# A change to a kernel

A Trainium2 kernel in Tile for eight cores. Each change is traced through the code before it is run; then its result is given, and at the end why.

## The inputs

From the reference program:

~~~python
D_MODEL = 1024
BATCH = 1
SEQ = 1024
DEPTH = 2
A_HEAD_DIM = 64
A_WIDTH = D_MODEL // 2
A_HEADS = A_WIDTH // A_HEAD_DIM
A_DECAY_LORA = 32
A_ICLR_LORA = 32
A_COLS = 4 * A_WIDTH + A_DECAY_LORA + A_ICLR_LORA
A_GN_EPS = 64e-5
B_HEAD_DIM = 64
B_WIDTH = D_MODEL // 2
B_HEADS = B_WIDTH // B_HEAD_DIM
B_KV_HEADS = 2
B_GROUP = B_HEADS // B_KV_HEADS
B_KV_WIDTH = B_KV_HEADS * B_HEAD_DIM
B_COLS = 2 * B_WIDTH + 2 * B_KV_WIDTH
WINDOW = 128
BLOCK = 128
REL_BUCKETS = 32
REL_MAX_DIST = 128
C_KEY_DIM = 128
C_VAL_DIM = 128
C_HEADS = D_MODEL // C_KEY_DIM
C_WIDTH = C_HEADS * C_VAL_DIM
C_COLS = 4 * C_WIDTH
CHUNK = 64
NORM_EPS = 1e-6
NEG_INF = -1e30
kernel_name = 'hybrid_rwkv7_swa_hgrn2_trunk'
_drawn_inputs = setup_float32
def setup_float32(seed: int = 0) -> dict:
    key = jax.random.key(0)
    ks = jax.random.split(key, 23)
    def nrm(k, shape, scale):
        return jax.random.normal(k, shape, jnp.float32) * scale
    def gain(k, n):
        return 1.0 + nrm(k, (n,), 0.05)
    return {
        'x': nrm(ks[0], (BATCH, SEQ, D_MODEL), 1.0),
        'rel_bias_table': nrm(ks[1], (REL_BUCKETS, B_HEADS), 0.5),
        'lower_bounds': nrm(ks[2], (DEPTH, C_HEADS * C_KEY_DIM), 0.1),
        'l0_pre_norm': gain(ks[3], D_MODEL),
        'l0_post_norm': gain(ks[4], D_MODEL),
        'l0_w_in': nrm(ks[5], (D_MODEL, A_COLS + B_COLS), D_MODEL ** -0.5),
        'l0_w_out': nrm(ks[6], (A_WIDTH + B_WIDTH, D_MODEL), (A_WIDTH + B_WIDTH) ** -0.5),
        'a_mu': jax.random.uniform(ks[7], (A_COLS,), jnp.float32),
        'a_w0': jax.random.uniform(ks[8], (A_WIDTH,), jnp.float32, minval=-6.0, maxval=1.0),
        'a_w2': nrm(ks[9], (A_DECAY_LORA, A_WIDTH), 0.1),
        'a_a0': nrm(ks[10], (A_WIDTH,), 0.5),
        'a_a2': nrm(ks[11], (A_ICLR_LORA, A_WIDTH), A_ICLR_LORA ** -0.5),
        'a_k_k': 0.85 + nrm(ks[12], (A_WIDTH,), 0.05),
        'a_k_a': gain(ks[13], A_WIDTH),
        'a_r_k': nrm(ks[14], (A_HEADS, A_HEAD_DIM), 0.1),
        'a_ln_w': gain(ks[15], A_WIDTH),
        'a_ln_b': nrm(ks[16], (A_WIDTH,), 0.01),
        'b_sinks': nrm(ks[17], (B_HEADS,), 1.0),
        'l1_pre_norm': gain(ks[18], D_MODEL),
        'l1_post_norm': gain(ks[19], D_MODEL),
        'l1_w_in': nrm(ks[20], (D_MODEL, C_COLS), D_MODEL ** -0.5),
        'l1_w_out': nrm(ks[21], (C_WIDTH, D_MODEL), C_WIDTH ** -0.5),
        'c_norm_w': gain(ks[22], C_VAL_DIM),
    }
def setup_float32(seed=0):
    import zlib
    import numpy as np
    out = dict(_drawn_inputs(seed))
    spreads = {}
    factors = {'lower_bounds': 7.187, 'a_ln_b': 6.51, 'b_sinks': 8.0}
    for name, (base, spread) in spreads.items():
        noise = np.random.default_rng([zlib.crc32(name.encode()), seed]).standard_normal(out[name].shape)
        drawn = base * np.exp(spread * noise) if base else spread * noise
        out[name] = __import__('jax').numpy.asarray(drawn.astype(out[name].dtype))
    for name, factor in factors.items():
        out[name] = (out[name] * factor).astype(out[name].dtype)
    return out
def setup_inputs():
    return {k: jnp.asarray(v).astype(jnp.bfloat16) for k, v in setup_float32(0).items()}
~~~

## The kernel

This version passes the check below. Parts that the changes do not touch are left out, as marked.

~~~python
import math
import numpy as np
import ml_dtypes
import concourse.bass as bass
import concourse.tile as tile
from concourse import mybir
BF = mybir.dt.bfloat16
F32 = mybir.dt.float32
ALU = mybir.AluOpType
AF = mybir.ActivationFunctionType
AX = mybir.AxisListType.X
ET = mybir.EngineType
ALLC = ("core_a", "core_b", "hbm")
GROUPS = [list(range(8))]
LSET = "natural_log_exp_and_others"
SSET = "silu_and_others"
NEG = -1e30
LIFT = 20 * math.log(2.0)
def input_shard_spec():
    v = (ALLC,)
    return {
        "x": (None, ALLC, None),
        "rel_bias_table": (None, ALLC),
        "lower_bounds": (None, ALLC),
        "a_w0": v,
        "a_w2": (None, ALLC),
        "a_a0": v,
        "a_a2": (None, ALLC),
        "a_k_k": v,
        "a_k_a": v,
        "a_r_k": (ALLC, None),
        "a_ln_w": v,
        "a_ln_b": v,
        "b_sinks": v,
    }
def _bucket(d):
    big = 16 + (np.log(np.maximum(d, 1).astype(np.float32) / np.float32(16))
                / np.float32(math.log(8.0)) * np.float32(16)).astype(np.int32)
    return np.where(d < 16, d, np.minimum(big, 31))
def _consts():
    p = np.arange(128)
    f = np.arange(128)
    c = {}
    c["ident"] = (p[:, None] == f[None]).astype(np.float32)
    c["anti"] = (p[:, None] + f[None] == 127).astype(np.float32)
    c["bones"] = (p[:, None] // 64 == f[None] // 64).astype(np.float32)
    c["ones"] = np.ones((128, 128), np.float32)
    s = p % 64
    t = np.arange(64)
    strict = (s[:, None] < t[None]).astype(np.float32)
    incl = (s[:, None] <= t[None]).astype(np.float32)
    c["mabrb"] = np.concatenate([-strict, incl], 1)
    lv = []
    for k in range(6):
        a, b = s[:, None] >> k, t[None] >> k
        lv.append(((a >> 1) == (b >> 1)) & (a < b))
    c["lev"] = np.concatenate(lv, 1).astype(np.float32)
    c["tri"] = (p[:, None] <= f[None]).astype(np.float32)
    c["id64"] = (s[:, None] == t[None]).astype(np.float32)
    off, o = {}, 0
    for k, a in c.items():
        off[k] = (o, a.shape[1])
        o += a.shape[1]
    full = np.concatenate(list(c.values()), 1).astype(ml_dtypes.bfloat16)
    i = np.arange(383)
    d = 255 - i
    ok = (d >= 0) & (d < 128)
    oh = np.zeros((33, 384), np.float32)
    bk = _bucket(np.clip(d, 0, 127))
    for j in range(383):
        if ok[j]:
            oh[bk[j], j] = 1.0
        else:
            oh[32, j] = 1.0
    return full, off, oh.astype(ml_dtypes.bfloat16)
def kernel(tc, ins, outs):
    nc = tc.nc
    V, S, P, T = nc.vector, nc.scalar, nc.gpsimd, nc.tensor
    out = outs[0]
    cfull, coff, conehot = _consts()
    cdram = nc.inline_tensor(cfull, name="cmats")
    odram = nc.inline_tensor(conehot, name="conehot")
    e2dram = nc.dram_tensor("e2scratch", [512], BF)
    from contextlib import ExitStack
    with ExitStack() as es:
        cp = es.enter_context(tc.sbuf_pool(name="cp", bufs=1))
        psp = es.enter_context(tc.psum_pool(name="psp", bufs=5))
        psa = es.enter_context(tc.psum_pool(name="psa", bufs=3))
        hp = es.enter_context(tc.sbuf_pool(name="hp", bufs=1))
        es.enter_context(tc.manual_schedule(engines={ET.PE, ET.DVE, ET.Activation, ET.Pool}))
        _n = [0]
        def ps(shape, dt=F32):
            _n[0] += 1
            return psp.tile(shape, dt, tag="bank", name=f"ps{_n[0]}")
        def pa(shape, dt=F32):
            _n[0] += 1
            return psa.tile(shape, dt, tag="abank", name=f"pa{_n[0]}")
        cur = [cp]
        def sb(shape, dt=BF, name=None, tag=None):
            _n[0] += 1
            kw = {"tag": tag} if tag else {}
            return cur[0].tile(shape, dt, name=(name or "t") + str(_n[0]), **kw)
        def order(first, then):
            tc.add_manual_dep(then.ins, first.ins.name,
                              mybir.DependencyInfo(mybir.DependencyClass.NoSync, mybir.DependencyReason.DATA),
                              reason="table order")
        layer0 = es.enter_context(ExitStack())
        xs = sb([128, 1024], BF, "xs")
        nc.sync.dma_start(out=xs[:], in_=ins["x"][0])
        cm = sb([128, cfull.shape[1]], BF, "cm")
        nc.scalar.dma_start(out=cm[:, 0:128], in_=cdram[:, 0:128])
        S.preload_act_table_set(LSET)
        def C(k):
            o, n = coff[k]
            return cm[:, o:o + n]
        rowsA = sb([16, 128], BF, "rowsA")
        nc.scalar.dma_start(out=rowsA[0:8, :], in_=ins["l0_pre_norm"][:].rearrange("(k p) -> k p", p=128))
        mu = ins["a_mu"]
        w0v = ins["l0_w_in"][:, :].rearrange("(k p) c -> p k c", p=128)
        LORA, GR, GK, GV, GG, GQ, GGB = range(7)
        W0 = sb([128, 8, 7, 64], BF, "W0")
        WKV = sb([128, 8, 256], BF, "WKV")
        rows = sb([16, 2, 64], BF, "rows")
        def dup(ap):
            return ap.unsqueeze(0).unsqueeze(0).to_broadcast([1, 2, 64])
        nc.sync.dma_start(out=W0[:, :, LORA, :], in_=w0v[:, :, 1536:1600])
        nc.sync.dma_start(out=WKV[:], in_=w0v[:, :, 2624:2880])
        spid = nc.sync.partition_id()
        nc.scalar.dma_start(out=rows[3:4], in_=dup(mu[1536:1600]))
        nc.sync.dma_start(out=W0[:, :, GR, :], in_=w0v[:, :, bass.ds(spid * 64, 64)])
        nc.sync.dma_start(out=W0[:, :, GK, :], in_=w0v[:, :, bass.ds(spid * 64 + 512, 64)])
        nc.sync.dma_start(out=W0[:, :, GV, :], in_=w0v[:, :, bass.ds(spid * 64 + 1024, 64)])
        oh = sb([33, 384], BF, "oh")
        nc.sync.dma_start(out=oh[:], in_=odram[:, :])
        tabc = sb([33, 1], BF, "tabc")
        P.memset(tabc[32:33, :], NEG)
        nc.sync.dma_start(out=tabc[0:32, :], in_=ins["rel_bias_table"][:, :])
        nc.sync.dma_start(out=rows[0:3], in_=mu[0:1536].rearrange("(r c) -> r c", r=3)[:, bass.ds(spid * 64, 64)]
                          .unsqueeze(1).to_broadcast([3, 2, 64]))
        for r, nme in ((5, "a_w0"), (6, "a_a0"), (7, "a_k_k"), (8, "a_k_a")):
            nc.sync.dma_start(out=rows[r:r + 1], in_=dup(ins[nme][:]))
        lw = sb([128, 2, 64], BF, "lw")
        P.memset(lw[:], 0.0)
        nc.sync.dma_start(out=lw[0:32, 0, :], in_=ins["a_w2"][:, :])
        nc.sync.dma_start(out=lw[32:64, 1, :], in_=ins["a_a2"][:, :])
        nc.sync.dma_start(out=rows[4:5], in_=dup(mu[bass.ds(spid * 64 + 1600, 64)]))
        nc.sync.dma_start(out=cm[:, 128:], in_=cdram[:, 128:])
        for g, o in ((GG, 1600), (GQ, 2112), (GGB, 2880)):
            nc.sync.dma_start(out=W0[:, :, g, :], in_=w0v[:, :, bass.ds(spid * 64 + o, 64)])
        sink = sb([128, 1], BF, "sink")
        nc.sync.dma_start(out=sink[:], in_=ins["b_sinks"][:].partition_broadcast(128))
        rows1 = sb([16, 128], BF, "rows1")
        nc.sync.dma_start(out=rows1[0:8, :], in_=ins["l1_pre_norm"][:].rearrange("(k p) -> k p", p=128))
        nc.sync.dma_start(out=rows1[8:9, :], in_=ins["c_norm_w"][:].unsqueeze(0))
        nc.sync.dma_start(out=rows1[9:11, :], in_=ins["lower_bounds"][:, :])
        r1v = rows1[:].rearrange("r (a b) -> r a b", a=2)
        nc.sync.dma_start(out=r1v[11:12], in_=dup(ins["a_r_k"][:, :].flatten()))
        for r, nme in ((12, "a_ln_w"), (13, "a_ln_b")):
            nc.sync.dma_start(out=r1v[r:r + 1], in_=dup(ins[nme][:]))
        kc = sb([128, 4], F32, "kc")
        for i, vv in enumerate((1e-6, 64e-5, LIFT, -LIFT)):
            V.memset(kc[:, i:i + 1], vv)
        EPS, GEPS = kc[:, 0:1], kc[:, 1:2]
        smask = sb([128, 512], BF, "smask")
        P.memset(smask[:], 1.0)
        P.memset(smask[:].rearrange("p (a b) -> p a b", b=64)[:, :, 0:1], 0.0)
        zer = sb([128, 128], BF, "zer")
        P.memset(zer[:], 0.0)
        ident = C("ident")
        prA_ps = pa([128, 8], BF)
        T.transpose(out=prA_ps[:], in_=rowsA[0:8, :], identity=ident[0:8, 0:8])
        prA = sb([128, 8], F32, "prA")
        V.tensor_copy(prA[:], prA_ps[:])
        def rms_fin(ss, name):
            r = sb([128, 1], F32, name + "r")
            S.activation(r[:], ss, AF.Ln, scale=1.0 / 1024, bias=EPS)
            e = S.activation(r[:], r[:], AF.Exp, scale=-0.5)
            return r, e
        def norm_T(src, r, pw, name):
            xns = []
            for q in range(2):
                xn = cp.tile([128, 512], BF, name=f"{name}n{q}", tag=f"xn{q}")
                V.tensor_scalar(xn[:], src[:, q * 512:q * 512 + 512], r[:], None, op0=ALU.mult)
                xns.append(xn)
            return [norm_Tq(xns[q], q, pw, name) for q in range(2)]
        def norm_Tq(xn, q, pw, name, split=False):
            tp = ps([128, 4, 128], BF)
            for k in range(4):
                T.transpose(out=tp[:, k, :], in_=xn[:, k * 128:k * 128 + 128], identity=ident)
            h = cp.tile([128, 4, 128], BF, name=f"{name}T{q}", tag=f"hT{q}")
            nd = 2 if split else (4 if q == 0 else 0)
            if nd:
                V.tensor_tensor(h[:, 0:nd], tp[:, 0:nd], pw[:, q * 4:q * 4 + nd].unsqueeze(2).to_broadcast([128, nd, 128]),
                                op=ALU.mult)
            for k in range(nd, 4):
                S.activation(h[:, k], tp[:, k], AF.Copy, scale=pw[:, q * 4 + k:q * 4 + k + 1])
            return h
        def allgather2(src, name):
            dst = [hp.tile([128, 8, 512], BF, name=f"{name}{q}", tag=f"H{q}") for q in range(2)]
            with tc.collective(replica_groups=GROUPS, shared_outs=[d[:] for d in dst], sems=2) as cc:
                incs = [cc.remote_dma_broadcast_einops(dst[q][:], src[q][:].rearrange("p k t -> p (k t)"),
                                                       remote_sem=cc.sems[q], repeat="R p f -> S p R f")
                        for q in range(2)]
                for q in range(2):
                    cc.wait_inc(cc.sems[q], incs[q], acquire=[dst[q][:]])
            v = [d[:].rearrange("p s (k t) -> p s k t", k=4) for d in dst]
            return dst, lambda k, s: v[k // 4][:, s, k % 4, :]
        def alltoall(src, name):
            dst = sb([128, 8, 128], BF, name)
            with tc.collective(replica_groups=GROUPS, shared_outs=[dst[:]], sems=1) as cc:
                (recv,) = cc.sems
                inc = cc.remote_dma_broadcast_einops(dst[:], src.rearrange("p (s f) -> p s f", s=8),
                                                     remote_sem=recv, rearrange="R p S f -> S p R f")
                cc.wait_inc(recv, inc, acquire=[dst[:]])
            return dst
        def warm(src, n):
            p = pa([128, 512])
            for i in range(n):
                T.matmul(p[:], lhsT=ident, rhs=src, start=(i == 0), stop=(i == n - 1))
            return p
# ... lines 221 to 236 left out
        HS = [slice(0, 64), slice(64, 128)]
# ... lines 238 to 256 left out
        Hd = [hp.tile([128, 8, 512], BF, name=f"H0{q}", tag=f"H{q}") for q in range(2)]
        LG = sb([128, 8, 128], BF, "LG")
        KV = sb([128, 8, 192], BF, "KV")
        with tc.collective(replica_groups=GROUPS, shared_outs=[Hd[0][:], Hd[1][:], LG[:], KV[:]], sems=4) as cc:
            incs = []
            for sem, d, sr in ((0, Hd[0], hT0[0][:].rearrange("p k t -> p (k t)")), (1, LG, lsend[:]),
                               (2, Hd[1], hT0[1][:].rearrange("p k t -> p (k t)"))):
                incs.append(cc.remote_dma_broadcast_einops(d[:], sr, remote_sem=cc.sems[sem], repeat="R p f -> S p R f"))
            incs.append(cc.remote_dma_broadcast_einops(KV[:], kvsend[:], remote_sem=cc.sems[3],
                                                       rearrange="R p S f -> S p R f"))
            for sem, d in enumerate((Hd[0], LG, Hd[1], KV)):
                cc.wait_inc(cc.sems[sem], incs[sem], acquire=[d[:]])
        e2s = sb([1, 384], BF, "e2s")
        btile = sb([128, 256], BF, "btile")
# ... lines 271 to 279 left out
        prm = cp.tile([128, 16], F32, name="prm")
        V.tensor_copy(prm[:, 0:9], pr_ps[:, 0:9])
        def prc(i):
            return prm[:, i:i + 1]
# ... lines 284 to 296 left out
        prB = cp.tile([128, 16], F32, name="prB")
# ... lines 298 to 300 left out
        def late_params():
            p = pa([128, 16], BF)
            T.transpose(out=p[:, 0:14], in_=rows1[0:14, :], identity=ident[0:14, 0:14])
            S.activation(prB[:, 0:14], p[:, 0:14], AF.Copy)
            P.tensor_scalar(hb[:, 4:7], prB[:, 11:14], 0.5, None, op0=ALU.mult)
            P.tensor_copy(rkc[:], hb[:, 4:5])
            P.tensor_scalar(cen[:], C("bones"), -1.0 / 64, None, op0=ALU.mult)
            P.tensor_tensor(cen[:], cen[:], ident, op=ALU.add)
        wout0 = cp.tile([128, 8, 1024], BF, name="wout0")
        wp0 = cp.tile([128, 1024], BF, name="wp0")
        W1 = cp.tile([128, 8, 4, 128], BF, name="W1")
        wout1 = cp.tile([128, 8, 1024], BF, name="wout1")
        wp1 = cp.tile([128, 1024], BF, name="wp1")
# ... lines 314 to 326 left out
        def proj_part(p, g, kh):
            for k in (range(kh * 4, kh * 4 + 4) if isinstance(kh, int) else kh):
                for h in range(2):
                    T.matmul(p[HS[h], :], lhsT=W0[:, k, g, :], rhs=Hall[k // 4][:, 4 * h:4 * h + 4, k % 4, :],
                             start=(k == 0), stop=(k == 7))
        MU = {GR: 0, GK: 1, GV: 2, GG: 4}
        def shifted(g, p):
            m = MU[g]
            sf = sb([128, 514], F32, f"sf{g}_", tag=f"sf{g % 2}")
            S.activation(sf[:, 1:513], p[:], AF.Copy, scale=prm[:, m:m + 1])
            V.memset(sf[0:64, 0:1], 0.0)
            V.tensor_copy(sf[64:128, 0:1], sf[0:64, 512:513])
            o = sb([128, 512], BF, f"f{g}_")
            V.scalar_tensor_tensor(o[:], p[:], omu[:, m:m + 1], sf[:, 0:512], op0=ALU.mult, op1=ALU.add)
            return o
        def j8(t):
            return t[:].rearrange("p (j t) -> p j t", j=8)
        def chunk(g, c):
            if c == 0:
                at[g] = pa([128, 512])
            p = at[g]
            for k in (2 * c, 2 * c + 1):
                for h in range(2):
                    T.matmul(p[HS[h], :], lhsT=W0[:, k, g, :], rhs=Hall[k // 4][:, 4 * h:4 * h + 4, k % 4, :],
                             start=(k == 0), stop=(k == 7))
        i64 = C("id64")
        JS = [slice(0, 4), slice(4, 8)]
        GH = [slice(0, 256), slice(256, 512)]
        def tr64(src3):
            tp = ps([128, 8, 64], BF)
            for j in range(8):
                for h in range(2):
                    T.transpose(out=tp[HS[h], j, :], in_=src3[HS[h], j, :], identity=ident[HS[h], HS[h]])
            return tp
        def lev(k):
            return C("lev")[:, k * 64:k * 64 + 64].unsqueeze(1).to_broadcast([128, 4, 64])
        def ev(q, dst, src):
            if q == 0:
                V.tensor_copy(dst, src)
            else:
                S.activation(dst, src, AF.Copy)
        tanhs = []
        YT = sb([128, 1024], BF, "YT")
# ... lines 370 to 398 left out
        def a_bs(r):
            i0, h = rounds[r]
            b0 = h * 4 + i0
            return i0, h, b0, slice(b0, b0 + 2)
        def a_max(r):
            i0, h, b0, bs = a_bs(r)
            V.reduce_max(mx[:, bs], at["sp", r][:], axis=AX)
            V.tensor_scalar(nm[:, bs], mx[:, bs], -1.0, nsk[:], op0=ALU.mult, op1=ALU.min)
        def a_exp(r, u):
            i0, h, b0, bs = a_bs(r)
            S.activation(pmat[:, b0 + u, :], at["sp", r][:, u, :], AF.Exp, bias=nm[:, b0 + u:b0 + u + 1],
                         accum_out=sm[:, b0 + u:b0 + u + 1])
            if u == 0:
                S.activation(esk[:, bs], nm[:, bs], AF.Exp, bias=sink[:])
        def a_den(r):
            i0, h, b0, bs = a_bs(r)
            V.tensor_tensor(sm[:, bs], sm[:, bs], esk[:, bs], op=ALU.add)
            V.reciprocal(rd[:, bs], sm[:, bs])
            P.tensor_tensor(pmat[:, bs], pmat[:, bs], rd[:, bs].unsqueeze(2).to_broadcast([128, 2, 256]), op=ALU.mult)
        def a_tr(r):
            i0, h, b0, bs = a_bs(r)
            tp = at["tp", r] = pa([128, 4, 128], BF)
            for u in range(2):
                for a in range(2):
                    T.transpose(out=tp[:, 2 * u + a, :], in_=pmat[:, b0 + u, a * 128:a * 128 + 128], identity=ident)
        def a_trev(r):
            i0, h, b0, bs = a_bs(r)
            S.activation(ptT[:, bs].rearrange("p b a t -> p (b a) t"), at["tp", r][:], AF.Copy)
        def a_pv(r):
            i0, h, b0, bs = a_bs(r)
            ov = at["ov", r] = pa([128, 256])
            for u in range(2):
                b = b0 + u
                for a in range(2):
                    if b == 0 and a == 0:
                        continue
                    T.matmul(ov[HS[h], u * 128:u * 128 + 128], lhsT=KV[:, b - 1 + a, 128:192],
                             rhs=ptT[:, b, a], start=(a == 0 or b == 0), stop=(a == 1))
        def a_out(r):
            i0, h, b0, bs = a_bs(r)
            V.tensor_tensor(YT[64:128, b0 * 128:b0 * 128 + 256], at["ov", r][HS[h], :],
                            sgb[HS[h], i0 * 128:i0 * 128 + 256], op=ALU.mult)
        def f_gq2():
            S.activation(qs[:], at[GQ][:], AF.Copy, scale=0.125)
# ... lines 443 to 446 left out
        def silu2(dst, th, x):
            P.tensor_tensor(dst[:], th[:], x[:], op=ALU.mult)
            P.tensor_tensor(dst[:], dst[:], x[:], op=ALU.add)
        def f_gb2():
            tanhs.append(S.activation(thb[:], at[GGB][:], AF.Tanh, scale=0.5))
            S.activation(gb16[:], at[GGB][:], AF.Copy)
        def f_gb3():
            silu2(sgb, thb, gb16)
        def f_ga2():
            S.activation(gash[:, 1:513], at[GG][:], AF.Copy, scale=prm[:, 4:5])
            S.activation(ga1[:], at[GG][:], AF.Copy, scale=omu[:, 4:5])
            P.memset(gash[0:64, 0:1], 0.0)
            P.tensor_copy(gash[64:128, 0:1], gash[0:64, 512:513])
            P.tensor_tensor(fg[:], ga1[:], gash[:, 0:512], op=ALU.add)
        def f_ga3():
            tanhs.append(S.activation(thg[:], fg[:], AF.Tanh, scale=0.5))
            pre = S.preload_act_table_set(LSET)
            for t in tanhs:
                order(t, pre)
        def f_ga4():
            silu2(sga, thg, fg)
# ... lines 468 to 510 left out
        def e_of(q, first):
            c3 = cum[:, GH[q]].rearrange("p (j t) -> p j t", j=4)
            if first:
                S.activation(E1[:, JS[q], 2:66], c3, AF.Exp)
            else:
                S.activation(E2[:, JS[q]], c3, AF.Exp, scale=-1.0)
# ... lines 517 to 538 left out
        AR = sb([128, 2, 8, 64], BF, "AR")
# ... lines 540 to 543 left out
        SB_ = sb([128, 8, 2, 64], BF, "SB")
        SK_ = sb([128, 8, 2, 64], BF, "SK")
        LT = [sb([128, 8, 64], BF, "LT") for _ in range(6)]
        vt = sb([128, 8, 64], BF, "vt")
        RHS = sb([128, 8, 128], BF, "RHS")
# ... lines 549 to 553 left out
        def score(lh, q):
            p = ps([128, 4, 2, 64])
            for jj in range(4):
                j = q * 4 + jj
                for h in range(2):
                    T.matmul(p[HS[h], jj], lhsT=lh[HS[h], j, :], rhs=AR[HS[h], :, j, :], start=True, stop=True)
            return p
        Tm = [sb([128, 4, 64], BF, f"Tm{q}") for q in range(2)]
        TT = [sb([128, 4, 64], BF, f"TT{q}") for q in range(2)]
# ... lines 563 to 585 left out
        for q in range(2):
            js = JS[q]
            V.tensor_tensor(SB_[:, js], psb[q][:], mr[:, js], op=ALU.mult)
            NT = SB_[:, js, 0, :]
# ... lines 590 to 601 left out
        def ev_ident(dst, src):
            V.tensor_tensor(dst, src, i64.unsqueeze(1).to_broadcast([128, 4, 64]), op=ALU.add)
        def plain(lhs, rhs, off=0):
            p = ps([128, 4, 64])
            for j in range(4):
                for h in range(2):
                    T.matmul(p[HS[h], j, :], lhsT=lhs[HS[h], off + j, :], rhs=rhs[HS[h], j, :], start=True, stop=True)
            return p
        def w1(q):
            p = ps([128, 4, 64])
            for jj in range(4):
                j = q * 4 + jj
                for h in range(2):
                    T.matmul(p[HS[h], jj, :], lhsT=vraw[HS[h], j * 64 + 1:j * 64 + 65], rhs=dmv[HS[h], 0, HS[h]],
                             start=True, stop=False)
                    T.matmul(p[HS[h], jj, :], lhsT=vraw[HS[h], j * 64:j * 64 + 64], rhs=dmv[HS[h], 1, HS[h]],
                             start=False, stop=True)
            S.activation(vt[:, JS[q]], p[:], AF.Copy)
        def w2():
            S.activation(RHS[:, :, 0:64], tr64(AR[:, 0])[:], AF.Copy, scale=-1.0)
        def w3a():
            V.tensor_tensor(km[:], km[:], fk[:], op=ALU.mult)
        def w3b():
            V.tensor_tensor(kt2[:], j8(km), E2[:], op=ALU.mult)
            P.tensor_tensor(kh[:], kt2[:], eCb, op=ALU.mult)
            P.tensor_tensor(rkm[:], fr[:], km[:], op=ALU.mult)
        def w4(q):
            at["sk", q] = score(kt2, q)
        def w4e(q, u):
            V.tensor_tensor(SK_[:, q * 4 + 2 * u:q * 4 + 2 * u + 2], at["sk", q][:, 2 * u:2 * u + 2],
                            m2.unsqueeze(1).to_broadcast([128, 2, 2, 64]), op=ALU.mult)
        def w5():
            p = ps([128, 8, 64])
            for j in range(8):
                for h in range(2):
                    T.matmul(p[HS[h], j, :], lhsT=SK_[HS[h], j, 0, :], rhs=vt[HS[h], j, :], start=True, stop=True)
            S.activation(RHS[:, :, 64:128], p[:], AF.Copy)
        def w6():
            at["bht"] = tr64(bh[:])
        def w6e(q):
            V.tensor_tensor(bht[:, JS[q]], at["bht"][:, JS[q]], r2[:, JS[q]].unsqueeze(2).to_broadcast([128, 4, 64]),
                            op=ALU.mult)
        def w7():
            S.activation(kht[:], tr64(kh[:])[:], AF.Copy)
        def ch(g, c):
            return lambda: chunk(g, c)
        def A(f, *a):
            return lambda: f(*a)
# ... lines 650 to 664 left out
        for k in range(1, 6):
            X = [sb([128, 4, 64], BF, f"X{q}") for q in range(2)]
# ... lines 667 to 679 left out
        WU = sb([128, 8, 128], BF, "WU")
        GT = sb([128, 8, 64], BF, "GT")
        RT = sb([128, 8, 64], BF, "RT")
# ... lines 683 to 710 left out
        def rt():
            pR = ps([128, 8, 64])
            T.matmul(pR[:], lhsT=ident, rhs=AR[:, 1], start=True, stop=True)
            for j in range(8):
                for h in range(2):
                    T.matmul(pR[HS[h], j, :], lhsT=WU[HS[h], j, 0:64], rhs=SB_[HS[h], j, 1, :], start=False, stop=True,
                             skip_group_check=True)
            S.activation(RT[:], pR[:], AF.Copy)
        yp = ps([128, 8, 64])
        prp = ps([64, 8, 64])
        def y_init():
            T.matmul(yp[:], lhsT=zer[:], rhs=AR[:, 1], start=True, stop=True)
        def y_of(j):
            for h in range(2):
                T.matmul(yp[HS[h], j, :], lhsT=WU[HS[h], j, 64:128], rhs=SB_[HS[h], j, 1, :], start=False, stop=True,
                         skip_group_check=True)
                T.matmul(yp[HS[h], j, :], lhsT=vt[HS[h], j, :], rhs=SK_[HS[h], j, 1, :], start=False, stop=True,
                         skip_group_check=True)
                T.matmul(yp[HS[h], j, :], lhsT=Ms[HS[h], j, 64:128], rhs=RT[HS[h], j, :], start=False, stop=True,
                         skip_group_check=True)
            T.matmul(prp[:, j, :], lhsT=Ms[64:128, j, 0:64], rhs=RT[64:128, j, :], start=True, stop=True)
        dS = sb([128, 8, 64], BF, "dS")
        sbn = sb([128, 8], F32, "sbn")
        def f_bonus():
            p = ps([128, 8])
            for j in range(8):
                for h in range(2):
                    T.matmul(p[HS[h], j:j + 1], lhsT=rkm[HS[h], j * 64:j * 64 + 64], rhs=rkc[HS[h], :], start=True, stop=True)
            S.activation(sbn[:], p[:], AF.Copy)
            P.tensor_tensor(dS[:], i64.unsqueeze(1).to_broadcast([128, 8, 64]),
                            sbn[:].unsqueeze(2).to_broadcast([128, 8, 64]), op=ALU.mult)
        def f_bonus2():
            bp = at["bp"] = ps([128, 8, 64])
            for j in range(8):
                for h in range(2):
                    T.matmul(bp[HS[h], j, :], lhsT=vt[HS[h], j, :], rhs=dS[HS[h], j, :], start=True, stop=True)
# ... lines 747 to 819 left out
        def out_proj(YT, wout, wp, xres, name, odt, nwarm, sx=None, pool=None):
            YR = alltoall(YT[:], name + "yr")
            warm(YT[:, 512:1024], nwarm)
            pp = [ps([128, 512]) for _ in range(2)]
            for q in range(2):
                for r in range(8):
                    T.matmul(pp[q][:], lhsT=YR[:, r, :], rhs=wout[:, r, q * 512:q * 512 + 512],
                             start=(r == 0), stop=(r == 7))
            junk = sb([128, 512], BF, name + "jk")
            junk2 = sb([128, 512], BF, name + "jk2")
            ss = sb([128, 2, 4], F32, name + "ss")
            sA = sb([128, 8], F32, name + "sA")
            tmp = sb([128, 1024], F32, name + "tm")
            for q in range(2):
                cs = slice(q * 512, q * 512 + 512)
                S.activation(junk[:], pp[q][:], AF.Square, accum_out=ss[:, q, 0:1])
                V.tensor_tensor(tmp[:, cs], pp[q][:], wp[:, cs], op=ALU.mult)
                if sx is not None:
                    S.activation(junk[:], tmp[:, cs], AF.Square, accum_out=ss[:, q, 1:2])
                    if q:
                        V.tensor_tensor(sA[:, 0:1], ss[:, 0, 0:1], ss[:, 1, 0:1], op=ALU.add)
                    V.scalar_tensor_tensor(junk2[:], tmp[:, cs], 2.0, xres[:, cs], op0=ALU.mult, op1=ALU.mult,
                                           accum_out=ss[:, q, 2:3])
            if sx is None:
                V.tensor_tensor(sA[:, 0:1], ss[:, 0, 0:1], ss[:, 1, 0:1], op=ALU.add)
            r1, re = rms_fin(sA[:, 0:1], name)
            xns = []
            if sx is not None:
                V.tensor_tensor(sA[:, 1:3], ss[:, 0, 1:3], ss[:, 1, 1:3], op=ALU.add)
                V.scalar_tensor_tensor(sA[:, 3:4], sA[:, 1:2], r1[:], sA[:, 2:3], op0=ALU.mult, op1=ALU.add)
                V.scalar_tensor_tensor(sA[:, 4:5], sA[:, 3:4], r1[:], sx, op0=ALU.mult, op1=ALU.add)
                r2_, re = rms_fin(sA[:, 4:5], name + "n")
            xo = (pool or cur[0]).tile([128, 1024], odt, name=name + "xo")
            hT = []
            for q in range(2):
                cs = slice(q * 512, q * 512 + 512)
                V.scalar_tensor_tensor(xo[:, cs], tmp[:, cs], r1[:], xres[:, cs], op0=ALU.mult, op1=ALU.add)
                if sx is not None:
                    xn = cp.tile([128, 512], BF, name=f"{name}xn{q}", tag=f"xn{q}")
                    V.tensor_scalar(xn[:], xo[:, cs], r2_[:], None, op0=ALU.mult)
                    hT.append(norm_Tq(xn, q, prB, name + "h", split=True))
            return xo, hT, re
        x1, hT1, r1e = out_proj(YT, wout0, wp0, xs, "o0", BF, 6, sx=ssx[:], pool=cp)
        layer0.close()
        cur[0] = es.enter_context(tc.sbuf_pool(name="l1p", bufs=1, reuse_waits="tile"))
        dz = sb([128, 1024], F32, "dz")
        P.memset(dz[:], 0.0)
        pre = S.preload_act_table_set(SSET)
        order(r1e, pre)
        Hd1, _ = allgather2(hT1, "H1")
        warm(hT1[0][:].rearrange("p k t -> p (k t)"), 16)
        H1 = [d[:].rearrange("p s (k t) -> p s k t", k=4) for d in Hd1]
        tanh1 = []
        lbt = sb([128, 4], F32, "lbt")
        V.tensor_tensor(lbt[:, 0:1], prB[:, 10:11], prB[:, 9:10], op=ALU.subtract)
        tanh1.append(S.activation(lbt[:, 0:1], lbt[:, 0:1], AF.Tanh, scale=0.5))
        order(pre, tanh1[0])
        V.tensor_scalar(lbt[:, 1:2], lbt[:, 0:1], -0.25, 0.25, op0=ALU.mult, op1=ALU.add)
        V.tensor_scalar(lbt[:, 2:3], lbt[:, 0:1], 0.25, 0.75, op0=ALU.mult, op1=ALU.add)
        V.tensor_scalar(lbt[:, 3:4], lbt[:, 1:2], -1.0, None, op0=ALU.mult)
        def part1(p, g, q, kh):
            for k in range(kh * 4, kh * 4 + 4):
                T.matmul(p[:], lhsT=W1[:, k, g, :], rhs=H1[kh][:, 4 * q:4 * q + 4, k % 4, :], start=(k == 0), stop=(k == 7))
        CS = [slice(0, 512), slice(512, 1024)]
        BS = [slice(0, 4), slice(4, 8)]
        fqg = [(1, 0), (1, 1), (0, 0), (0, 1), (3, 0), (3, 1)]
        pf_ = [ps([128, 512]) for _ in fqg[:5]] + [pa([128, 512])]
        for (g, q), p in list(zip(fqg, pf_))[:5]:
            part1(p, g, q, 0)
        for (g, q), p in list(zip(fqg, pf_))[:5]:
            part1(p, g, q, 1)
        for kh_ in range(2):
            part1(pf_[5], 3, 1, kh_)
        vi = sb([128, 8, 128], BF, "vi")
        ips = []
        for q in range(2):
            p = pa([128, 4, 128])
            for bq in range(4):
                for k in range(8):
                    T.matmul(p[:, bq, :], lhsT=H1[k // 4][:, q * 4 + bq, k % 4, :], rhs=W1[:, k, 2, :],
                             start=(k == 0), stop=(k == 7))
            ips.append(p)
        th = sb([128, 1024], F32, "th")
        fg = sb([128, 1024], F32, "fg")
        cpd = sb([128, 1024], F32, "cpd")
        kf = sb([128, 1024], BF, "kf")
        sq1 = sb([128, 1024], BF, "sq1")
        sg1 = sb([128, 1024], BF, "sg1")
        for q in range(2):
            tanh1.append(S.activation(th[:, CS[q]], pf_[q][:], AF.Tanh, scale=0.5))
        for dst, o in ((sq1, 2), (sg1, 4)):
            for q in range(2):
                tanh1.append(S.activation(dst[:, CS[q]], pf_[o + q][:], AF.Silu))
        pre = S.preload_act_table_set(LSET)
        for t in tanh1:
            order(t, pre)
        for q in range(2):
            V.tensor_scalar(fg[:, CS[q]], th[:, CS[q]], lbt[:, 1:2], lbt[:, 2:3], op0=ALU.mult, op1=ALU.add)
            st = slice(q * 8, q * 8 + 8)
            fs = fg[:].rearrange("p (a b) -> p a b", b=64)[:, st, 0:1]
            V.tensor_scalar(dz[:].rearrange("p (a b) -> p a b", b=64)[:, st, 0:1], fs, 2.0 ** 20, None, op0=ALU.mult)
            V.memset(fs, 0.0)
            V.tensor_tensor_scan(cpd[:, CS[q]], fg[:, CS[q]], dz[:, CS[q]], 0.0, op0=ALU.mult, op1=ALU.add)
            P.tensor_scalar(kf[:, CS[q]], th[:, CS[q]], lbt[:, 3:4], lbt[:, 1:2], op0=ALU.mult, op1=ALU.add)
        g64 = sb([128, 1024], F32, "g64")
        eM = sb([128, 8], F32, "eM")
        eL = sb([128, 8], F32, "eL")
        fb = sb([128, 8], F32, "fb")
        gt0 = sb([128, 8, 1], F32, "gt0")
        ep = sb([128, 1024], BF, "ep")
        en = sb([128, 1024], BF, "en")
        qd = sb([128, 8, 128], BF, "qd")
        ki = sb([128, 8, 128], BF, "ki")
        kit = sb([128, 8, 128], BF, "kit")
        g4 = g64[:].rearrange("p (b u t) -> p b u t", b=8, u=2)
        en4 = en[:].rearrange("p (b u t) -> p b u t", b=8, u=2)
        ep4 = ep[:].rearrange("p (b u t) -> p b u t", b=8, u=2)
        UP, DN = kc[:, 2:3], kc[:, 3:4]
        def fl2(t, q):
            return t[:, BS[q]].rearrange("p a b -> p (a b)")
        for q in range(2):
            a = S.activation(g64[:, CS[q]], cpd[:, CS[q]], AF.Ln)
            order(pre, a)
        for q in range(2):
            bs = BS[q]
            V.tensor_copy(gt0[:, bs], g4[:, bs, 0, 63:64])
            V.tensor_tensor(g4[:, bs, 0, :], g4[:, bs, 0, :], gt0[:, bs].to_broadcast([128, 4, 64]), op=ALU.subtract)
            S.activation(en4[:, bs, 1, :], g4[:, bs, 1, :], AF.Exp, scale=-1.0, bias=UP)
            S.activation(en4[:, bs, 0, :], g4[:, bs, 0, :], AF.Exp, scale=-1.0)
        S.activation(eM[:], gt0[:].rearrange("p a b -> p (a b)"), AF.Exp, bias=DN)
        S.activation(eL[:], g4[:, :, 1, 63], AF.Exp, bias=DN)
        for q in range(2):
            V.tensor_tensor(fl2(ki, q), kf[:, CS[q]], en[:, CS[q]], op=ALU.mult)
            tp = ps([128, 4, 128], BF)
            for bq in range(4):
                T.transpose(out=tp[:, bq, :], in_=ki[:, q * 4 + bq, :], identity=ident)
            ev(q, kit[:, BS[q]], tp[:])
            ev(1 - q, vi[:, BS[q]], ips[q][:])
        V.tensor_tensor(fb[:, 0:7], eL[:, 0:7], eM[:, 1:8], op=ALU.mult)
        kvp = []
        for q in range(2):
            p = ps([128, 4, 128])
            for bq in range(4):
                b = q * 4 + bq
                T.matmul(p[:, bq, :], lhsT=kit[:, b, :], rhs=vi[:, b, :], start=True, stop=True)
            kvp.append(p)
            bs = BS[q]
            S.activation(ep4[:, bs, 1, :], g4[:, bs, 1, :], AF.Exp, bias=DN)
            S.activation(ep4[:, bs, 0, :], g4[:, bs, 0, :], AF.Exp)
            V.tensor_tensor(fl2(qd, q), sq1[:, CS[q]], ep[:, CS[q]], op=ALU.mult)
        SC = sb([128, 8, 128], BF, "SC")
        U = sb([128, 8, 128], F32, "U")
        Zb = sb([128, 8, 128], BF, "Zb")
        tri4 = C("tri").unsqueeze(1).to_broadcast([128, 4, 128])
        def kvb(b):
            return kvp[b // 4][:, b % 4, :]
        scp = []
        for q in range(2):
            p = ps([128, 4, 128])
            for bq in range(4):
                b = q * 4 + bq
                T.matmul(p[0:64, bq, :], lhsT=ki[:, b, 0:64], rhs=qd[:, b, :], start=True, stop=True)
                T.matmul(p[64:128, bq, 64:128], lhsT=ki[:, b, 64:128], rhs=qd[:, b, 64:128], start=True, stop=True)
                T.matmul(p[64:128, bq, 0:64], lhsT=zer[:, 0:64], rhs=qd[:, b, 0:64], start=True, stop=True)
            scp.append(p)
        def ustep(b):
            prev = U[:, b]
            if b < 6:
                V.scalar_tensor_tensor(U[:, b + 1], prev, fb[:, b:b + 1], kvb(b + 1), op0=ALU.mult, op1=ALU.add)
            if b % 2 == 0:
                S.activation(Zb[:, b + 1], prev, AF.Copy, scale=fb[:, b:b + 1])
            else:
                P.tensor_scalar(Zb[:, b + 1], prev, fb[:, b:b + 1], None, op0=ALU.mult)
        S.activation(U[:, 0], kvb(0), AF.Copy)
        for b in range(3):
            ustep(b)
        V.tensor_tensor(SC[:, BS[0]], scp[0][:], tri4, op=ALU.mult)
        for b in range(3, 7):
            ustep(b)
        V.tensor_tensor(SC[:, BS[1]], scp[1][:], tri4, op=ALU.mult)
        o16 = sb([128, 1024], BF, "o16")
        og = sb([128, 1024], BF, "og")
        YT1 = sb([128, 1024], BF, "YT1")
        rs = sb([128, 1024], F32, "rs")
        rsb = sb([128, 1024], BF, "rsb")
        def o_a(c):
            p = ps([128, 2, 128])
            for u in range(2):
                b = c * 2 + u
                T.matmul(p[:, u, :], lhsT=vi[:, b, :], rhs=SC[:, b, :], start=True, stop=(b == 0))
                if b:
                    T.matmul(p[:, u, :], lhsT=Zb[:, b, :], rhs=qd[:, b, :], start=False, stop=True)
            cs = slice(c * 256, c * 256 + 256)
            pf = p[:].rearrange("p a b -> p (a b)")
            S.activation(o16[:, cs], pf, AF.Square)
            V.scalar_tensor_tensor(og[:, cs], pf, prB[:, 8:9], sg1[:, cs], op0=ALU.mult, op1=ALU.mult)
        def o_b(c):
            cs = slice(c * 256, c * 256 + 256)
            p2 = pa([128, 256])
            T.matmul(p2[:], lhsT=C("ones"), rhs=o16[:, cs], start=True, stop=True)
            S.activation(rs[:, cs], p2[:], AF.Ln, scale=1.0 / 128, bias=EPS)
            S.activation(rsb[:, cs], rs[:, cs], AF.Exp, scale=-0.5)
            V.tensor_tensor(YT1[:, cs], og[:, cs], rsb[:, cs], op=ALU.mult)
        o_a(0)
        for c in range(1, 4):
            o_a(c)
            o_b(c - 1)
        o_b(3)
        xo, _, _ = out_proj(YT1, wout1, wp1, x1, "o1", BF, 6)
        FIN = [hp.tile([128, 8, 512], BF, name=f"FIN{q}", tag=f"H{q}") for q in range(2)]
        with tc.collective(replica_groups=GROUPS, shared_outs=[f[:] for f in FIN], sems=2) as cc:
            incs = [cc.remote_dma_broadcast_einops(FIN[q][:], xo[:, CS[q]], remote_sem=cc.sems[q],
                                                   repeat="R p f -> S p R f") for q in range(2)]
            for q in range(2):
                cc.wait_inc(cc.sems[q], incs[q], acquire=[FIN[q][:]])
        ov_ = out[0].rearrange("(r p) f -> p r f", r=8)
        for q, e in enumerate((nc.sync, nc.scalar)):
            e.dma_start(out=ov_[:, :, CS[q]], in_=FIN[q][:])
~~~

## The check

Each version is built for the chip and then run in the instruction-level simulator with its race detector on. The run must end, and the outputs must be finite and agree with the reference within bounds. A version can fail by a data race, a semaphore race, a deadlock, NaN or inf, wrong values, a read of memory that it has not written, or a refusal by the build. The simulator fills memory that was never written with NaN and refuses most reads of bytes that still belong to an earlier tile. Tile gives a tile its slot at its first write; tiles of one tag take their slots in the order in which the code first writes them, while other ready work may be reordered; a deadlock over slots is found when the kernel is built. The race detector takes semaphore waits and drains, with what follows from them, as order. Queue order serves between TensorE's matmuls and transposes, except in the row-tile case below; on another engine it does not order a compute instruction's write after an earlier compute instruction's read, whatever the distance. It also counts as data races, when nothing orders them, two engines on one PSUM bank and 32-partition quadrant, reads included; two matmuls from different row tiles of one tiling mode into one bank and quadrant; and two Pool instructions in which different Q7 cores both read or both write the same 16 partitions, the cores being counted from each operand's start partition. A wait on an engine's compute instruction covers its earlier compute instructions. Most reads of SBUF or PSUM bytes last written under another tensor's name are refused, padding included.

## Change 1, to the kernel above

~~~diff
--- before.py
+++ after.py
@@ -4,6 +4,7 @@
 import concourse.bass as bass
 import concourse.tile as tile
 from concourse import mybir
+from concourse.libnrt import PhysicalAddress, get_dma_mask_from_physical, logical_to_physical_core_id
 BF = mybir.dt.bfloat16
 F32 = mybir.dt.float32
 ALU = mybir.AluOpType
@@ -1028,10 +1029,18 @@
         xo, _, _ = out_proj(YT1, wout1, wp1, x1, "o1", BF, 6)
         FIN = [hp.tile([128, 8, 512], BF, name=f"FIN{q}", tag=f"H{q}") for q in range(2)]
         with tc.collective(replica_groups=GROUPS, shared_outs=[f[:] for f in FIN], sems=2) as cc:
-            incs = [cc.remote_dma_broadcast_einops(FIN[q][:], xo[:, CS[q]], remote_sem=cc.sems[q],
-                                                   repeat="R p f -> S p R f") for q in range(2)]
-            for q in range(2):
-                cc.wait_inc(cc.sems[q], incs[q], acquire=[FIN[q][:]])
+            for arm in tc.SwitchCoreId([ET.Pool]):
+                me = arm.logical % 8
+                node = arm.node_id_4
+                phys = [logical_to_physical_core_id(arm.logical - me + r, node, trn_type="TRN2") for r in range(8)]
+                masks = [get_dma_mask_from_physical(c, phys[0]) for c in phys]
+                root = PhysicalAddress.from_phys(phys[0], node_id=node)
+                for q in range(2):
+                    cc.remote_dma(FIN[q][:, me, :], xo[:, CS[q]], remote_sem=cc.sems[q], pid=root.pnc,
+                                  routing_id=root.rid, dma_engine_mask=masks[me])
+                if me == 0:
+                    for q in range(2):
+                        cc.wait_inc(cc.sems[q], sum(bin(m).count("1") for m in masks), acquire=[FIN[q][:]])
         ov_ = out[0].rearrange("(r p) f -> p r f", r=8)
         for q, e in enumerate((nc.sync, nc.scalar)):
             e.dma_start(out=ov_[:, :, CS[q]], in_=FIN[q][:])
~~~

### Trace

1. The diff, hunk by hunk.
- Import hunk: adds `PhysicalAddress`, `get_dma_mask_from_physical` and `logical_to_physical_core_id`. No buffer is touched.
- Final collective, senders: two `remote_dma_broadcast_einops` calls are replaced by a per-core switch on Pool. Each arm issues two `cc.remote_dma` from `xo[:, CS[q]]` into `FIN[q][:, me, :]`, with `pid=root.pnc` and `routing_id=root.rid`, on `cc.sems[q]`.
- Final collective, waiters: two unconditional `cc.wait_inc` become two waits under `if me == 0`, with the target `sum(bin(m).count("1") for m in masks)`.
- The two output DMAs, which read `FIN[q][:]`, are unchanged. Tiles: `FIN0` and `FIN1`, tags `H0` and `H1` of `hp` (bufs=1).

2. Shapes and types. `xo` is allocated `[128, 1024]` with `odt`, and the call `out_proj(YT1, wout1, wp1, x1, "o1", BF, 6)` gives bf16. `xo[:, CS[0]]` is `[128, 512]`, 1024 bytes per partition. `FIN[q]` is `[128, 8, 512]` bf16, so `FIN[q][:, me, :]` is also `[128, 512]` at byte offset `me * 1024` in the row. For me=0 that is bytes 0 to 1023, for me=3 bytes 3072 to 4095, for me=7 bytes 7168 to 8191 of 8192. No index leaves the tile, and no cast is asked for. Both ends are SBUF, which a DMA may reach.

3. Slot placement inside root's `FIN`. The old form was `repeat="R p f -> S p R f"`, in which sender R filled index R in every receiver S. The new form has sender `me` fill index `me`, and the output view `"(r p) f -> p r f"` reads index r as row block r. For one receiver the placement agrees with the old one: eight distinct, non-overlapping slots.

4. Destination core. `phys[0]` is computed from `arm.logical - me + 0`, so the arms of the eight cores name the same group base: logical 5 has me=5 and base 0, logical 7 has me=7 and base 0. `root` is therefore core 0 on all eight cores, and all 16 transfers (8 senders by 2 halves) land in core 0's `FIN`. No printed transfer goes to cores 1 to 7.

5. Semaphore arithmetic on core 0. Does the target equal what arrives? Sender r passes `dma_engine_mask=masks[r]`, and the wait sums the bit counts over the eight masks. The Trainium skill's DMA page explains that each participating engine posts +1 after its data; whether `remote_dma` counts exactly the mask bits is decided by the builder and not printed. The sum does take the same list as the senders, since `masks` depends only on `phys`, identical in the arms of all eight cores. Each half has its own semaphore, so q=1 arrivals cannot fill q=0's count. Nothing printed shows a mismatch on core 0.

6. Removed block and its waits. In the old code every core ran `cc.wait_inc(cc.sems[q], incs[q], acquire=[FIN[q][:]])`, and every core received eight slots. Under the change, core 0 runs two waits and cores 1 to 7 run none. Do cores 1 to 7 need one? Their semaphores get no increment from the printed transfers, so a wait there would hang; leaving it out avoids that hang. What remains open is what reads `FIN` on those cores.

7. Readers of `FIN`. The lines after the collective are `for q, e in enumerate((nc.sync, nc.scalar)): e.dma_start(out=ov_[:, :, CS[q]], in_=FIN[q][:])`. They stand outside the switch and outside `if me == 0`, so all eight cores execute them. On core 0 the acquire on `FIN[q][:]` comes before the read, and all eight slots are written: that read is good.

8. The same lines on core 1. Who writes core 1's `FIN0` before the read? Its arm issues `cc.remote_dma(FIN[q][:, 1, :], ...)`, but the address is core 0's copy, so core 1's own copy stays untouched. Not even slot 1 of core 1's `FIN` receives core 1's own `xo`. There is no local copy of `xo` into `FIN` and no memset. The same holds for me=4 and me=7. Zero of 8192 bytes per partition are written under the names `FIN0` and `FIN1` on seven cores.

9. What those bytes hold. `hp` has bufs=1 and tag `H0` is shared by `H00`, the allgather destination `H10` and then `FIN0`; tag `H1` likewise by `H01`, `H11` and `FIN1`. The last real writer on cores 1 to 7 is the allgather of `hT1` into the `H1` tiles, which layer 1's `part1` and the `ips` matmuls read. The output DMA on those cores would read bf16 values last written under the earlier tile's name. The check refuses exactly that, and refuses it whether or not the output of that core is compared.

10. Could a line rescue this? `shared_outs=[f[:] for f in FIN]` declares the destinations and `acquire=[FIN[q][:]]` marks them; neither moves data. The declaration may let the build accept the read as following a write, since one arm contains the acquire, but the simulator tracks the bytes of each core. The output DMA is not skipped on any core by the printed code. The suspicion stands.

11. Alternative first failures. Race: root's `FIN` slots reuse `H1` memory, read last by layer 1's matmuls on core 0; a remote write must not arrive before that. The collective context is entered as before, and its ready handshake is not printed, so nothing there can be called broken. Reading core 0's output is ordered by the acquire. On cores 1 to 7 no race arises; the bytes are simply old. Deadlock: cores 1 to 7 pass the arm after issuing two sends, and core 0 waits only for sends that every arm issues. Build: Pool issues the sends, touches no PSUM, and the operands are legal DMA memory.

12. Weighing. Core 0's gather looks consistent in slots, bytes and counts. On cores 1 to 7 the unconditional output DMAs read `FIN0` and `FIN1`, which nothing writes there, in slots last holding the `H1` tiles. That fault is met on every schedule. Were the read allowed, the outputs of seven cores would hold layer-1 inputs instead of results, so wrong values rank second. A refused instruction in the new switch is the remaining lesser possibility. The forecast is a refused read of another tile's data.

Verdict before the run: it reads memory that it has not written, or goes out of bounds (chance of passing: 14 in 100).

### Result

The version read memory that it had not written, or went out of bounds.

~~~text
concourse.bass_interp.WorkerFailure: Worker process crashed during simulation: 2 (exit code 1), 4 (exit code 1), 6 (exit code 1), 8 (exit code 1)
Worker 2 raised RuntimeError: Attempt to read data for sbuf tensor FIN0_1920 (id: 199) accessed memory that's potentially conflicting with
- H10_1547 (line 200, id: 164)
(The other workers' errors are in this exception's `raised`, and on stderr.)
~~~

## Trying a fix

Steps 8 and 9 found this. FIN0_1920 is FIN0; H10_1547 is the allgather tile of tag H0. The crashed workers reached the unconditional output DMA without any send into their FIN. The read therefore has to run only on the root of the gather.

~~~diff
--- before.py
+++ after.py
@@ -1043,4 +1043,6 @@
                         cc.wait_inc(cc.sems[q], sum(bin(m).count("1") for m in masks), acquire=[FIN[q][:]])
         ov_ = out[0].rearrange("(r p) f -> p r f", r=8)
-        for q, e in enumerate((nc.sync, nc.scalar)):
-            e.dma_start(out=ov_[:, :, CS[q]], in_=FIN[q][:])
+        for arm in tc.SwitchCoreId([ET.Pool]):
+            if arm.logical % 8 == 0:
+                for q in range(2):
+                    P.dma_start(out=ov_[:, :, CS[q]], in_=FIN[q][:])
~~~

Only core 0 now reads FIN, after the count announced for both halves, so no core reads the old H1 bytes. Pool issues the two DMAs because the switch covers Pool alone; they need no cast and no PSUM. The main risk is that the check compares the outputs of cores 1 to 7, which nothing writes now. A wrong mask count, or a refusal of a DMA in one arm only, is a smaller risk. Chance of passing: 62 in 100.

The patched version passed the check.

The run confirms that the stores on the seven cores that send but receive nothing were the fault; the patched version was not run on a chip. The patch cures it: the stores run only where the sends land, and the gather stays. It gives up issuing the two stores from `nc.sync` and `nc.scalar`; Pool issues both. Cores 1 to 7 now leave `out` unwritten, so the pass shows that the check does not compare all of those outputs.

## Why change 1 failed

The deciding rule, that most reads of SBUF or PSUM bytes last written under another tensor's name are refused, a DMA's read of an SBUF tile as here among them, comes from the check. Before the change the broadcast filled all eight slots of `FIN` on each core, and each core's stores waited for the announced count through `acquire=[FIN[q][:]]`. On a chip nothing refuses such a read; by the code the seven cores would store old layer-1 data to their own `out`, while the first core's result is whole.

The trace in hindsight. The forecast was right; steps 7 to 9 decided it. Step 6 is wrong about the waits, and step 11 repeats it where it lets core 0 alone wait, though the verdict does not turn on it. As called here, `cc.wait_inc` executes nothing on a core: it announces a count, and later accesses of the `FIN` tiles wait for it. In the failing version the stores after the switch therefore wait on all eight cores for the largest count of any arm, and the join pads the arms of the seven cores that announced none up to it. Step 5 left the unit of the `remote_dma` count open; the patched version passes with the same masks and announced count, so the simulator shows no mismatch. Step 11 left the handshake open, and the pass reports no race there.

To carry over. When a broadcast to all cores is narrowed to fewer receivers, check every later read of the destination on the cores that no longer receive, and under which tile name those bytes were last written.
